# A change to a kernel

A Trainium2 kernel in Tile. Each change is traced through the code before it is run; then its result is given, and at the end why.

## The reference

~~~python
import numpy as np
def setup_inputs():
    return {
        "x": np.random.randn(8192, 8192).astype(np.float32),
    }
def reference(x: np.ndarray) -> np.ndarray:
    a, b = np.split(x, 2, axis=-1)
    return a * (1 / (1 + np.exp(-b)))
import numpy as _np_drawn
_drawn = setup_inputs
def setup_inputs():
    _np_drawn.random.seed(32211537)
    return _drawn()
~~~

## The kernel

This version passes the check below.

~~~python
from contextlib import ExitStack
import concourse.bass as bass
import concourse.tile as tile
from concourse import mybir
from concourse._compat import with_exitstack
P = 128
R = 2
SLOTS = 2
QUARTERS = [slice(k * 1024, (k + 1) * 1024) for k in range(4)]
HALVES = [slice(0, 2048), slice(2048, 4096)]
SOFT = range(2, 21)
class _Program:
    def __init__(self, nc, x, out):
        self.nc = nc
        fp32 = mybir.dt.float32
        n_rows, n_cols = x.shape
        self.half = n_cols // 2
        self.n_tiles = n_rows // (P * R) + 1
        bounds = [0, *range(P, n_rows, P * R), n_rows]
        self.r = [(b - a) // P for a, b in zip(bounds, bounds[1:])]
        per = lambda t: [t[a:b].rearrange("(p r) m -> p (r m)", p=P) for a, b in zip(bounds, bounds[1:])]
        self.x, self.out = per(x), per(out)
        self.xs = [nc.alloc_sbuf_tensor(f"x_sb{s}", [P, R * n_cols], fp32).ap() for s in range(SLOTS)]
        self.os = [nc.alloc_sbuf_tensor(f"o_sb{s}", [P, R * self.half], fp32).ap() for s in range(SLOTS)]
        self.loaded = [nc.alloc_semaphore(f"loaded{s}") for s in range(SLOTS)]
        self.ready = [nc.alloc_semaphore(f"ready{s}") for s in range(SLOTS)]
        self.product = nc.alloc_semaphore("product")
        self.sigmoid = nc.alloc_semaphore("sigmoid")
        self.row = nc.alloc_semaphore("row")
        self.soft = [nc.alloc_semaphore(f"soft{s}") for s in range(SLOTS)]
        self.arrived = nc.alloc_semaphore("arrived")
        self.last = nc.alloc_semaphore("last")
        self.to_ready, self.stored, self.softs = [0] * SLOTS, [0] * SLOTS, [0] * SLOTS
        self.products = self.sigmoids = self.lasts = 0
        self.done = {}
    def load(self, i, rows=None, landed=None):
        s, rows = i % SLOTS, rows or slice(0, self.r[i])
        part = slice(rows.start * 2 * self.half, rows.stop * 2 * self.half)
        ins = self.nc.sync.dma_start(out=self.xs[s][:, part], in_=self.x[i][:, part])
        ins.then_inc(landed or self.loaded[s], 16)
        if i >= SLOTS:
            ins._wait_ge(self.product, self.done[i - SLOTS])
        return ins
    def work(self, i, pieces):
        nc, s = self.nc, i % SLOTS
        rows = self.xs[s].rearrange("p (r h m) -> p r h m", r=R, h=2)
        packed = self.os[s].rearrange("p (r m) -> p r m", r=R)
        waits = []
        for k, (r, c) in enumerate(pieces):
            b = rows[:, r, 1, c]
            sig = nc.scalar.activation(out=b, in_=b, func=mybir.ActivationFunctionType.Sigmoid)
            if k == 0:
                sig._wait_ge(self.loaded[s], 16 * (i // SLOTS + 1))
                self.to_ready[s] += 1 + self.stored[s]
                waits.append((self.ready[s], self.to_ready[s]))
                sig.then_inc(self.ready[s], 1)
                self.stored[s] = 0
            else:
                if i == 1 and r.start == 1 and c.start == 0:
                    sig._wait_ge(self.row, 16)
                self.sigmoids += 1
                waits.append((self.sigmoid, self.sigmoids))
                sig.then_inc(self.sigmoid, 1)
        for (r, c), wait in zip(pieces, waits):
            mul = nc.vector.tensor_mul(out=packed[:, r, c], in0=rows[:, r, 0, c], in1=rows[:, r, 1, c])
            mul._wait_ge(*wait)
            mul.then_inc(self.product, 1)
            self.products += 1
        self.done[i] = self.products
    def store(self, i, lo=0, hi=None, products=None):
        s, final = i % SLOTS, i == self.n_tiles - 1
        hi = self.r[i] * self.half if hi is None else hi
        queue = self.nc.sync if final else self.nc.gpsimd if i in SOFT else self.nc.scalar
        ins = queue.dma_start(out=self.out[i][:, lo:hi], in_=self.os[s][:, lo:hi])
        ins._wait_ge(self.product, self.done[i] if products is None else products)
        if final:
            self.lasts += 16
            ins.then_inc(self.last, 16)
        elif i in SOFT:
            self.softs[s] += 16
            ins.then_inc(self.soft[s], 16)
        else:
            self.stored[s] += 16
            ins.then_inc(self.ready[s], 16)
        if i - 1 in SOFT:
            self.relay(i - 1)
        return ins
    def relay(self, i):
        s = i % SLOTS
        self.nc.gpsimd.wait_ge(self.soft[s], self.softs[s]).then_inc(self.ready[s], 16)
        self.stored[s] += 16
    def trace(self):
        n, half = self.n_tiles, self.half
        one = slice(0, 1)
        whole = [(slice(0, R), slice(0, half))]
        by_row = [(slice(r, r + 1), slice(0, half)) for r in range(R)]
        by_half = [(slice(0, R), c) for c in HALVES]
        works = {0: [(one, c) for c in (QUARTERS[0], QUARTERS[1], HALVES[1])], 1: by_row,
                 n - 2: by_half, n - 1: [(one, c) for c in HALVES]}
        self.load(1, slice(0, 1))
        self.load(1, slice(1, 2), self.row)
        for i in range(n):
            self.work(i, works.get(i, whole))
            if i + SLOTS < n:
                self.load(i + SLOTS)
            if i == 0:
                self.store(0, 0, half // 4, 1)
                self.store(0, half // 4, half, 3)
            elif i < n - 1:
                self.store(i)
        for k, c in enumerate(HALVES):
            self.store(n - 1, c.start, c.stop, self.products - 1 + k)
    def close(self):
        nc, s = self.nc, (self.n_tiles - 2) % SLOTS
        for engine in (nc.scalar, nc.vector, nc.sync):
            engine.drain().then_inc(self.arrived, 1)
        nc.gpsimd.wait_ge(self.arrived, 3)
        nc.gpsimd.wait_ge(self.ready[s], self.to_ready[s] + self.stored[s])
        ids = sorted(h.num for h in (*self.loaded, *self.ready, self.product, self.sigmoid, self.row, *self.soft, self.arrived))
        assert ids == list(range(ids[0], ids[-1] + 1)) and self.last.num not in ids
        nc.gpsimd.dma_reset(range(ids[0], ids[-1] + 1))
        nc.gpsimd.sem_clear(range(ids[0], ids[-1] + 1))
        nc.gpsimd.drain()
        nc.sync.wait_ge(self.last, self.lasts).then_inc(self.last, -self.lasts)
def _launch_early(nc):
    SP = mybir.EngineType.SP
    entry, body = (b.instructions for b in nc.main_func.blocks[:2])
    load = next(i for i in body if i.engine == SP and i.opcode == "DMACopy")
    assert not load.sync_info.on_wait
    body.remove(load)
    where = next(k for k, i in enumerate(entry) if i.engine == SP and i.opcode == "Drain")
    entry.insert(where, load)
@with_exitstack
def kernel_body(
    ctx: ExitStack,
    tc: tile.TileContext,
    x: bass.AP,
    out: bass.AP,
):
    nc = tc.nc
    prog = _Program(nc, x, out)
    tc.info.no_tile_sem_insts.add(prog.load(0).ins.name)
    tc.close()
    tc.compile()
    _launch_early(nc)
    prog.trace()
    prog.close()
_INS = ['x']
_OUTS = [((8192, 4096), 'float32')]
def kernel(**inputs):
    import numpy as _np
    import concourse.bacc as _bacc
    import concourse.tile as _tile
    from concourse import mybir as _mybir
    from concourse.bass_utils import run_bass_kernel_spmd as _run
    nc = _bacc.Bacc("TRN2", target_bir_lowering=False, num_devices=1)
    arrays, args = {}, []
    for name in _INS:
        a = _np.ascontiguousarray(inputs[name])
        if a.dtype.kind in "iu":
            a = a.astype(_np.int64)
        arrays[f"in_{name}_dram"] = a
        args.append(nc.dram_tensor(f"in_{name}_dram", a.shape, _mybir.dt.from_np(a.dtype), kind="ExternalInput").ap())
    for i, (shape, dtype) in enumerate(_OUTS):
        dt = _mybir.dt.from_np(_np.dtype(dtype))
        args.append(nc.dram_tensor(f"out_{i}_dram", shape, dt, kind="ExternalOutput").ap())
    with _tile.TileContext(nc) as tc:
        kernel_body(tc, *args)
    r = _run(nc, [arrays], core_ids=[0])
    got = tuple(r.results[0][f"out_{i}_dram"] for i in range(len(_OUTS)))
    return got[0]
~~~

## The check

Each version is built for the chip and then run in the instruction-level simulator with its race detector on. The run must end, and the outputs must be finite and agree with the reference within bounds. A version can fail by a data race, a semaphore race, a deadlock, NaN or inf, wrong values, a read of memory that it has not written, or a refusal by the build. The simulator fills memory that was never written with NaN and refuses most reads of bytes that still belong to an earlier tile. Tile gives a tile its slot at its first write; tiles of one tag take their slots in the order in which the code first writes them, while other ready work may be reordered; a deadlock over slots is found when the kernel is built. The race detector takes semaphore waits and drains, with what follows from them, as order. Queue order serves between TensorE's matmuls and transposes, except in the row-tile case below; on another engine it does not order a compute instruction's write after an earlier compute instruction's read, whatever the distance. It also counts as data races, when nothing orders them, two engines on one PSUM bank and 32-partition quadrant, reads included; two matmuls from different row tiles of one tiling mode into one bank and quadrant; and two Pool instructions in which different Q7 cores both read or both write the same 16 partitions, the cores being counted from each operand's start partition. A wait on an engine's compute instruction covers its earlier compute instructions. Most reads of SBUF or PSUM bytes last written under another tensor's name are refused, padding included.

## Change 1, to the kernel above

~~~diff
--- before.py
+++ after.py
@@ -8,7 +8,7 @@
 SLOTS = 2
 QUARTERS = [slice(k * 1024, (k + 1) * 1024) for k in range(4)]
 HALVES = [slice(0, 2048), slice(2048, 4096)]
-SOFT = range(2, 21)
+SOFT = range(2, 29)
 class _Program:
     def __init__(self, nc, x, out):
         self.nc = nc
@@ -40,12 +40,16 @@
         ins.then_inc(landed or self.loaded[s], 16)
         if i >= SLOTS:
             ins._wait_ge(self.product, self.done[i - SLOTS])
+        if i - 3 in SOFT and i % 3 == 1:
+            self.relay(i - 3, self.nc.sync)
         return ins
     def work(self, i, pieces):
         nc, s = self.nc, i % SLOTS
         rows = self.xs[s].rearrange("p (r h m) -> p r h m", r=R, h=2)
         packed = self.os[s].rearrange("p (r m) -> p r m", r=R)
         waits = []
+        if i - SLOTS in SOFT and i % 3 == 2:
+            nc.vector.wait_ge(self.soft[s], self.softs[s])
         for k, (r, c) in enumerate(pieces):
             b = rows[:, r, 1, c]
             sig = nc.scalar.activation(out=b, in_=b, func=mybir.ActivationFunctionType.Sigmoid)
@@ -82,12 +86,12 @@
         else:
             self.stored[s] += 16
             ins.then_inc(self.ready[s], 16)
-        if i - 1 in SOFT:
-            self.relay(i - 1)
+        if i - 1 in SOFT and i % 3 == 2:
+            self.relay(i - 1, self.nc.gpsimd)
         return ins
-    def relay(self, i):
+    def relay(self, i, engine):
         s = i % SLOTS
-        self.nc.gpsimd.wait_ge(self.soft[s], self.softs[s]).then_inc(self.ready[s], 16)
+        engine.wait_ge(self.soft[s], self.softs[s]).then_inc(self.ready[s], 16)
         self.stored[s] += 16
     def trace(self):
         n, half = self.n_tiles, self.half
~~~

### Trace

1. The hunks, in order.
   - `SOFT = range(2, 29)`: the stores of tiles 2 to 28, not 2 to 20, go on the gpsimd queue and count on `soft[s]`.
   - `load`: for `i - 3 in SOFT and i % 3 == 1`, a relay on sync, touching `soft` and `ready` of slot (i-3)%2.
   - `work`: for `i - SLOTS in SOFT and i % 3 == 2`, a vector wait on `soft[s]`.
   - `store`: the gpsimd relay of tile i-1 now happens only if `i % 3 == 2`.
   - `relay`: takes the engine as an argument; it still adds 16 to `ready[s]` and to `stored[s]`.

2. Sizes. There are 8192 rows in steps of 256 starting at 128, so `bounds` has 34 entries and `n_tiles` is 33. Tiles 0 and 32 have one row per partition, tiles 1 to 31 have two. No buffer grows. Tiles 29 to 31 store on scalar and 32 on sync. Slots are i%2, so `os[s]`, read by the store of tile j, is next overwritten by the multiplies of tile j+2. The order needed is: store j complete before those multiplies.

3. Which tiles j does each mechanism cover?
   - Sync relay: j = i-3, i%3 = 1, hence j%3 = 1. It is called from `self.load(i + SLOTS)` in iteration j+1.
   - Vector wait: j = i-2, i%3 = 2, hence j%3 = 0.
   - Gpsimd relay: j = i-1, i%3 = 2, hence j%3 = 1.
   
   Residue 1 appears twice and residue 2 not at all. The question is whether tiles 2, 5, 8, ..., 26 are ordered some other way.

4. First trips, slot 0.
   - work(0): `to_ready[0]` = 1. The two stores of tile 0 on scalar make `stored[0]` = 32.
   - work(2): `to_ready[0]` = 1 + 1 + 32 = 34, and `stored[0]` returns to 0. The multiply of tile 2 thus follows the stores of tile 0.
   - store(2): on gpsimd, waits `product` >= 6 (3 from tile 0, 2 from tile 1, 1 from tile 2), `softs[0]` = 16. `stored[0]` stays 0. The relay test has i-1 = 1, outside SOFT.
   - Iteration 3: work(3) has i%3 = 0, so no vector wait. load(5) has 5%3 = 2, no relay. store(3) has 3%3 = 0, so no relay of tile 2.
   - work(4): 4%3 = 1, so no vector wait. `to_ready[0]` = 34 + 1 + 0 = 35. That last unit comes from the Sigmoid of tile 4 itself.

5. Does any other chain bring the completion of store(2) to the multiply of tile 4? The multiply waits `ready[0]` >= 35. The Sigmoid of tile 4 waits `loaded[0]` >= 48, from load(4). That load waits `self.product` >= `self.done[2]` = 6, the same value that merely permits store(2) to begin. The scalar queue holds only Sigmoids and the stores of tiles 0 and 1 up to then; neither it, sync nor vector has waited on `soft[0]`. The increment of `soft[0]` by store(2) therefore reaches no engine on that path. The first wait on `soft[0]` is in iteration 5, the sync relay in load(7), for 32, traced after the multiply of tile 4 and needing store(4), which needs that multiply.

6. Could issue order serve instead? The store is a DMA on the gpsimd queue and the multiply is on vector, two separate instruction streams. The Trainium skill's DMA page makes the completion semaphore, at its full increment, the sign that data has landed; nothing earlier on the path of step 5 depends on it. So `out=packed[:, r, c]` of tile 4 writes all of `os[0]`, the bytes that `in_=self.os[s][:, lo:hi]` of tile 2 reads, with nothing between. The write-after-read is open on every schedule.

7. The double relay of residue 1, tile 4. In iteration 5, load(7) emits a sync wait for `soft[0]` >= 32 that adds 16 to `ready[0]`; store(5) then emits the same on gpsimd. `stored[0]` = 32, so work(6) waits 35 + 33 = 68, and 1 + 16 + 16 are supplied. The threshold needs every increment issued so far, so neither relay can stand in for another. The duplicate is wasteful but its sum agrees.

8. Is the shared `soft[0]` ambiguous, since stores 2 and 4 may both be in flight? The Skill's DMA page warns that two transfers on one semaphore can fill each other's intermediate counts. Here the only next wait is 32, the sum of both, and store(6) needs the multiply of tile 6, which waits for the relays. No partial wait at 16 exists on slot 0, so the value alone does not mislead. For slot 1, work(5) waits `soft[1]` >= 16 after store(3) alone; store(5) depends on the multiply of tile 5, behind that wait. It closes.

9. Deadlock from the sync relay? After load(7), sync stalls until store(4) lands, before load(8). Store(4) needs the multiply of tile 4, which needs load(4), already issued. No edge returns to load(8). The gpsimd relay follows the issue of store(5), whose multiply needs only load(5) and store(3). No cycle.

10. Middle and last trips. Tile 14 (residue 2): work(16) has 16%3 = 1, store(15) has residue 0, load(17) has residue 2, so it is open too. Tile 26: work(28) has residue 1, likewise open. Tile 27 is covered by the vector wait in work(29), 29%3 = 2. Tile 28 is relayed in load(31) and in store(29), ahead of work(30). The tail reaches `close` with matching `ready` counts.

11. Weighing. The counts balance and no cycle was found, so the run is not expected to stop. The remaining fault is certain: the store of tile 2 from `os[0]` and the multiply of tile 4 into it have no order, repeated for every SOFT tile with residue 2. The forecast is a data race in SBUF, met first at tile 4. Wrong values would be only a possible consequence of timing.

Verdict before the run: it fails with a data race (chance of passing: 2 in 100).

### Result

The version failed with a data race.

~~~text
RaceCondition: Single-core race (core 0)
WRITE(o_sb0) without proper synchronization with prior op READ(o_sb0) that updates soft0 to 16, but this WRITE only waited on soft0 >= 0. The prior op is SDMA packets on SWDGE queue 0 (qPoolDynamic) engines 0,1,2,3,4,5,6,7,8,9,10,11,12,13,14,15 (#0 on engine 0).
Prior Instruction I-104 :  PL DMACopy wait:S[product]>=6 out=[dt.float32@out_0_dram_set+1572864:[[8192, 128], [1, 8192]]] in=[dt.float32@o_sb0_set:[[8192, 128], [1, 8192]]] queue=qPoolDynamic mode=Copy oob_is_err=True cce_op=AluOpType.bypass single_packet=False ant_dge_precooked=False  update:S[soft0]+=16
Current Instruction I-110 : DVE TensorTensor wait:S[ready0]>=35 out=[dt.float32@o_sb0_set:[[8192, 128], [1, 8192]]] in=[dt.float32@x_sb0_set:[[16384, 128], [8192, 2], [1, 4096]], dt.float32@x_sb0_set+4096:[[16384, 128], [8192, 2], [1, 4096]]] op=AluOpType.mult  update:S[product]++1
~~~

## Trying a fix

Steps 3 to 5 found it: prior I-104 is store(2), updating soft0 to 16; current I-110 is tile 4's multiply, waiting only ready0 >= 35. The store's test `i % 3 == 2` set it off; it must be 0, so that i-1 has residue 2.

~~~diff
--- before.py
+++ after.py
@@ -87,5 +87,5 @@
             self.stored[s] += 16
             ins.then_inc(self.ready[s], 16)
-        if i - 1 in SOFT and i % 3 == 2:
+        if i - 1 in SOFT and i % 3 == 0:
             self.relay(i - 1, self.nc.gpsimd)
         return ins
~~~

Sync relays residue 1, vector waits for residue 0, gpsimd relays residue 2: each tile from 2 to 28 once. Tile 4 now waits ready0 >= 51, the relay of store(2) included. Each new store follows the wait that counted its predecessor on the slot. The new risk is a stall: gpsimd waits only after issuing store(j+1), whose multiply needs nothing from that relay. No cycle or uncounted increment appears up to close. Chance of passing: 93 in 100.

The patched version passed the check.

The run confirms that the patched version ends without a race or a deadlock; it was not run on a chip. The patch cures the fault and keeps the split over three engines: it drops a duplicate relay of residue 1, and gpsimd now waits for tiles of residue 2. No run tested the sync relay or the vector wait alone.

## Why change 1 failed

The rule is in the Trainium skill's DMA page: only the full completion semaphore shows that a transfer is finished. Before the change, `store` relayed every SOFT tile, so the threshold on `ready[s]` held the next multiply on the slot until the store had completed. A chip has the same unordered overwrite in the failing version, so the stored output can be corrupted; how often was not measured.

The trace in hindsight. Step 3 decided it by finding residue 1 served twice and residue 2 not at all; steps 4 and 5 then reached the reported pair.

One side claim is false. Step 9 says tile 5's "multiply needs only load(5) and store(3)". Its threshold is `ready[1]` >= 19 (1, then 18, then 19), which includes 16 from the store of tile 1 and three Sigmoids, and it stands behind tile 4's multiply on vector. The absence of a cycle still holds.

The message settles the race for tiles 2 and 4. The later open tiles, such as 14 and 26, follow from the same arithmetic, but no message names them.

To carry over. When the waits that protect a reused buffer are split among engines by a residue of a loop index, convert each call site's index to the tile whose store it covers, and check that every residue is covered at least once.
